# A change to a kernel

A Trainium2 kernel in raw Bass. Each change is traced through the code before it is run; then its result is given, and at the end why.

## The inputs

From the reference program:

~~~python
D_MODEL = 1024
BATCH = 1
SEQ = 256
DEPTH = 1
GRID_W = 64
NA_HEADS = 8
NA_HEAD_DIM = 64
NA_ROWS = 8
NA_COLS = 16
SWA_Q_HEADS = 8
SWA_KV_HEADS = 2
SWA_HEAD_DIM = 64
SWA_WINDOW = 128
SWA_BLOCK = 128
ROPE_THETA = 10000.0
N_EXPERTS = 32
TOP_K = 4
D_FF_EXPERT = 1024
SWIGLU_LIMIT = 7.0
SWIGLU_ALPHA = 1.702
EXPERT_BLOCK = 256
RMS_EPS = 1e-5
NA_WIDTH = NA_HEADS * NA_HEAD_DIM
SWA_Q_WIDTH = SWA_Q_HEADS * SWA_HEAD_DIM
SWA_KV_WIDTH = SWA_KV_HEADS * SWA_HEAD_DIM
IN_SIZES = (NA_WIDTH, NA_WIDTH, NA_WIDTH, SWA_Q_WIDTH, SWA_KV_WIDTH, SWA_KV_WIDTH, D_MODEL, D_MODEL)
D_IN = sum(IN_SIZES)
IN_SPLITS = tuple(int(v) for v in np.cumsum(IN_SIZES)[:-1])
kernel_name = 'hybrid_natten_swa_moe_encoder'
_drawn_inputs = setup_inputs
def setup_inputs(seed: int = 0) -> dict:
    key = jax.random.key(seed)
    ks = jax.random.split(key, 18)
    f32 = jnp.float32
    def nrm(k, shape, scale):
        return jax.random.normal(k, shape, f32) * scale
    return {
        'x': nrm(ks[0], (BATCH, SEQ, D_MODEL), 1.0),
        'norm1_g': 1.0 + nrm(ks[1], (DEPTH, D_MODEL), 0.02),
        'w_in': nrm(ks[2], (DEPTH, D_MODEL, D_IN), D_MODEL ** -0.5),
        'b_in': nrm(ks[3], (DEPTH, D_IN), 0.02),
        'na_rpb': nrm(ks[4], (DEPTH, NA_HEADS, 2 * NA_ROWS - 1, 2 * NA_COLS - 1), 0.5),
        'swa_sinks': nrm(ks[5], (DEPTH, SWA_Q_HEADS), 1.0),
        'w_up_a': nrm(ks[6], (DEPTH, NA_WIDTH, D_MODEL), NA_WIDTH ** -0.5),
        'w_up_b': nrm(ks[7], (DEPTH, SWA_Q_WIDTH, D_MODEL), SWA_Q_WIDTH ** -0.5),
        'w_out': nrm(ks[8], (DEPTH, D_MODEL, D_MODEL), D_MODEL ** -0.5),
        'norm2_g': 1.0 + nrm(ks[9], (DEPTH, D_MODEL), 0.02),
        'w_router': nrm(ks[10], (DEPTH, D_MODEL, N_EXPERTS), D_MODEL ** -0.5),
        'b_router': nrm(ks[11], (DEPTH, N_EXPERTS), 0.01),
        'w1': nrm(ks[12], (DEPTH, N_EXPERTS, D_MODEL, 2 * D_FF_EXPERT), D_MODEL ** -0.5),
        'b1': nrm(ks[13], (DEPTH, N_EXPERTS, 2 * D_FF_EXPERT), 0.02),
        'w2': nrm(ks[14], (DEPTH, N_EXPERTS, D_FF_EXPERT, D_MODEL), D_FF_EXPERT ** -0.5),
        'b2': nrm(ks[15], (DEPTH, N_EXPERTS, D_MODEL), 0.02),
        'final_g': 1.0 + nrm(ks[16], (D_MODEL,), 0.02),
    }
def setup_inputs(seed=0):
    import zlib
    import numpy as np
    out = dict(_drawn_inputs(seed))
    spreads = {}
    factors = {'swa_sinks': 64.0,
     'b1': 14.988,
     'b2': 17.365,
     'final_g': 23.39,
     'norm1_g': 3.84,
     'norm2_g': 4.646,
     'b_router': 5.13}
    for name, (base, spread) in spreads.items():
        noise = np.random.default_rng([zlib.crc32(name.encode()), seed]).standard_normal(out[name].shape)
        drawn = base * np.exp(spread * noise) if base else spread * noise
        out[name] = __import__('jax').numpy.asarray(drawn.astype(out[name].dtype))
    for name, factor in factors.items():
        out[name] = (out[name] * factor).astype(out[name].dtype)
    return out
~~~

## The kernel

This version passes the check below. Parts that the changes do not touch are left out, as marked.

~~~python
from contextlib import ExitStack
import numpy as np
import concourse.bass as bass
from concourse import mybir
F32 = mybir.dt.float32
BF16 = mybir.dt.bfloat16
I32 = mybir.dt.int32
ALU = mybir.AluOpType
ACT = mybir.ActivationFunctionType
AX = mybir.AxisListType
P = 128
D = 1024
T = 256
MT = T // P
KD = D // P
GRID_W, ROWS, NA_ROWS, NA_COLS = 64, 4, 8, 16
HEADS, DH = 8, 64
NA_W = HEADS * DH
KV_HEADS = 2
WINDOW = 128
THETA = 10000.0
E, TOPK, FF = 32, 4, 1024
LIMIT, ALPHA, EPS = 7.0, 1.702, 1e-5
D_IN = 3 * NA_W + NA_W + 2 * KV_HEADS * DH + 2 * D
SCALE = DH ** -0.5
CW = 256
SLOT_F = 2048
# ... lines 28 to 36 left out
CAP = 64
PARTS = 3
OVER = 16
OVER_MAX = T * TOPK // (CAP + 1)
NBC = E + OVER
# ... lines 42 to 51 left out
CONST = {}
# ... lines 53 to 57 left out
def shape_constants():
# ... lines 59 to 62 left out
    inv = (THETA ** (-np.arange(half, dtype=np.float32) / half)).astype(np.float32)
# ... lines 64 to 67 left out
    first = np.clip(col - NA_COLS // 2, 0, GRID_W - NA_COLS)[:, None]
# ... lines 69 to 81 left out
class Chain:
    def __init__(self, eng, sem):
        self.eng, self.sem, self.base, self.n = eng, sem, 0, 0
    def link(self, ins):
        ins.then_inc(self.sem, 1)
        self.n += 1
        self.eng.wait_ge(self.sem, self.base + self.n)
def build_block(nc, consts, vec_in, xT_in, norm1_g, w_in, b_in, na_rpb, swa_sinks, w_up_a, w_up_b, w_out,
                norm2_g, w_router, b_router, w1, b1, w2, b2, final_g, out):
    with ExitStack() as ctx:
        def sb(name, shape, dt=F32):
            return ctx.enter_context(nc.sbuf_tensor(name, shape, dt))
        def sem(name):
            return ctx.enter_context(nc.semaphore(name))
        ring = sb("ring", [P, 2 * PAIRS, SLOT_F])
        cst = sb("cst", [P, KEPT_W])
        x2n = sb("x2n", [P, MT, D])
        work = sb("work", [P, 3200])
        pairs = ring[:].rearrange("p (s two) n -> p s (two n)", two=2)
# ... lines 101 to 117 left out
        gate_s, sig_s, xgT = (cut(512 * n, 512) for n in range(3))
# ... lines 119 to 124 left out
        pick = cut(3072, 128).rearrange("p (m s) -> p m s", m=MT)
# ... lines 126 to 152 left out
        vec = sb("vec", [P, n_vec])
# ... lines 154 to 159 left out
        ssq = sb("ssq", [P, 3, MT])
        msq = sb("msq", [P, 3, MT])
        rstd = sb("rstd", [P, 3, MT])
        mx = sb("mx", [P, 2, 2])
        neg_mx = sb("neg_mx", [P, 2, 2])
        den = sb("den", [P, 2, 2])
        e_sink = sb("e_sink", [P, 2, 2])
        logT = cut(2816, T)
        logit = sb("logit", [P, MT, E + 4])
        left_over = sb("left_over", [P, MT, E + 4])
# ... lines 170 to 175 stand in the diff
        place = sb("place", [P, MT, NBC])
        share = sb("share", [P, MT, NBC])
        is_exp = sb("is_exp", [PARTS * E, NBC])
        shareT, placeT = gate_s[:, 0:T], sig_s[0:E, 0:T]
        extra = sb("extra", [E, 4])
        from_j = sb("from_j", [E, OVER])
        sel_off = sb("sel_off", [E, OVER])
        over = sb("over", [E, OVER])
        ctrl = sb("ctrl", [1, OVER + 1], I32)
        b1_pick = sb("b1_pick", [PARTS * E, CAP], BF16)
        bank = ctx.enter_context(nc.psum_tensor("bank", [P, 8, 512], F32))
        quarter = lambda b: bank[:, b, :].rearrange("p (a t) -> p a t", t=P)
        half_ = lambda b: bank[:, b, :].rearrange("p (a t) -> p a t", t=T)
        rank_done, consts_16 = sem("rank_done"), sem("consts_16")
# ... lines 190 to 195 left out
        kept_consts_landed = sem("kept_consts_landed")
# ... lines 197 to 201 left out
        half_used = sem("half_used")
        landed = [sem(f"chunk_landed{n}") for n in range(SLOTS + 1)]
        pair_landed = [[sem(f"pair_landed{par}_{c}") for c in range(W1_CH + W2_CH)] for par in range(2)]
        chunk_used = sem("chunk_used")
# ... lines 206 to 219 left out
        x2T_ready, x2_sq_ready, x2_summed = sem("x2T_ready"), sem("x2_sq_ready"), sem("x2_summed")
        x2_turned, x2n_ready, wr_ready, x2_ssq_done = sem("x2_turned"), sem("x2n_ready"), sem("wr_ready"), sem("x2_ssq_done")
        logT_done, logT_ready, log_done = sem("logT_done"), sem("logT_ready"), sem("log_done")
        top_ready, top_exp, chosen_ready, count_done = sem("top_ready"), sem("top_exp"), sem("chosen_ready"), sem("count_done")
# ... lines 224 to 229 stand in the diff
        scatT_done, scatT_ready, down_ready, scatter_done = sem("scatT_done"), sem("scatT_ready"), sem("down_ready"), sem("scatter_done")
        piece_landed = [sem(f"last_piece_landed{n}") for n in range(8)]
        z_done, square_act, act_out = sem("z_done"), sem("square_act"), sem("act_out")
        y_done, out_ready, out_stored = sem("y_done"), sem("out_ready"), sem("out_stored")
        def C(name):
            at = CONST[name]
            if at.start < KEPT_W:
                return cst[:, at]
            return attn_cst[:, at.start - KEPT_W:at.stop - KEPT_W]
        def slot_of(chunk):
            return (chunk - 1) % SLOTS if chunk else SLOTS
        def landings(chunk):
# ... lines 242 to 247 left out
        def pair_of(par, c):
            return c if par else BLK + c
        BLK = W1_CH + W2_CH
        LISTED = 9
# ... lines 252 to 260 left out
        BS, BT, BO, BK = 3, 5, 7, 3
        BF, BQ, BR = 4, 6, 7
        UPB = [4, 2, 0, 6]
        OUTB = [2, 3, 0]
        FIRST = [slice(0, 2), slice(2, 4), slice(4, KD)]
        BG, BU, BX, BH = 0, 1, 2, 3
        BY, LOG, LOGN, SSQ, RANK = 4, 1, 2, 0, 2
        def bcast(v, at, n):
            return bass.AP(v.tensor, at, [[0, P], [1, n]])
        def w_block(c, kh, a):
            w = ring[:, slot_of(c), :].rearrange("p (k n) -> p k n", n=CW)
            return w[:, 4 * kh:4 * kh + 4, a * P:(a + 1) * P]
        def h_block(kh, m):
# ... lines 274 to 279 stand in the diff
        @block.sync
        def _(sp):
            for n, ks in enumerate(FIRST):
                cols = slice(ks.start * CW, ks.stop * CW)
                sp.dma_start(xT[:, ks, :], xT_in[:, ks, :]).then_inc(xT_landed[n], 16)
# ... lines 285 to 293 left out
            def load_chunk(blk, c, par, used):
                sp.wait_ge(chunk_used, used)
                sp.dma_start(pairs[:, pair_of(par, c), :], pair_source(blk, c)).then_inc(pair_landed[par][c], 16)
            def pair_source(e, c, cols=slice(0, PAIR_F)):
                w, at = (w1, c) if c < W1_CH else (w2, c - W1_CH)
                return w[bass.ds(e, 1), :, at, cols].rearrange("e p n -> p (e n)")
            def load_half(blk, c, par, part, landed):
                cols = slice(part * SLOT_F, (part + 1) * SLOT_F)
                sp.dma_start(pairs[:, pair_of(par, c), cols], pair_source(blk, c, cols)).then_inc(landed, 16)
            for n in range(1, PRE):
                if n == SLOTS + 1:
                    load_chunk(0, 0, 0, 1)
                if n > SLOTS:
                    sp.wait_ge(chunk_used, n - SLOTS + 1)
                sp.dma_start(ring[:, slot_of(n), :], chunk_source(n)).then_inc(landed[slot_of(n)], 16)
                if n == 2:
                    sp.dma_start(attn_cst, consts[:, KEPT_W:]).then_inc(consts_landed, 16)
                    sp.dma_start(cst[:, P:], consts[:, P:KEPT_W]).then_inc(kept_consts_landed, 16)
# ... lines 312 to 333 left out
            sp.wait_ge(chunk_used, outp + 3)
            load_half(1, 5, 1, 0, half_landed[0])
            sp.wait_ge(chunk_used, PRE)
            load_half(1, 5, 1, 1, pair_landed[1][5])
            load_half(0, 5, 0, 0, pair_landed[0][5])
            for c in range(BLK):
# ... lines 340 to 342 left out
                sp.wait_ge(half_used, SPLIT.index(c) + 1)
                load_half(2, c, 0, 0, half_landed[2 + SPLIT.index(c)])
                sp.wait_ge(chunk_used, PRE + c + 1)
# ... lines 346 to 354 left out
            for c in range(BLK):
                if c == W1_CH:
                    sp.wait_ge(chunk_used, (E - 4) * BLK + PRE + BLK)
# ... lines 358 to 362 left out
                sp.wait_ge(chunk_used, (E - 3) * BLK + PRE + c + 1)
                for n, cols in LAST_CUTS[c]:
                    sp.dma_start(pairs[:, pair_of(1, c), cols], pair_source(E - 1, c, cols)).then_inc(piece_landed[n], 16)
            sp.wait_ge(chunk_used, PRE + (E - 1) * BLK + 1)
# ... lines 367 to 377 left out
            for m in range(MT):
                sp.wait_ge(out_ready, m + 1)
                sp.dma_start(out[0, m * P:(m + 1) * P, 0:512], x2n[:, m, 0:512]).then_inc(out_stored, 16)
            sp.wait_ge(out_stored, 2 * 16 * MT)
        @block.gpsimd
        def _(pool):
# ... lines 384 to 386 left out
            def power(n, tiles, count):
                pool.wait_ge(msq_ready, count)
                pool.tensor_tensor(rstd[:, n, tiles], msq[:, n, tiles], minus_half[:, tiles], ALU.pow).then_inc(rstd_ready, 1)
# ... lines 390 to 392 left out
            for hd in range(HEADS):
                v = na_bias[:, hd, :].rearrange("p (a c) -> p a c", c=GRID_W)
                mask = C("na_mask").rearrange("p (o c) -> p o c", o=1).to_broadcast([P, DR, GRID_W])
                pool.tensor_tensor(v, v, mask, ALU.add).then_inc(masked_bias, 1)
            pool.wait_ge(kept_consts_landed, 16)
            pool.tensor_copy(before_16[:], C("before")).then_inc(consts_16, 1)
            pool.memset(ones_16[:], 1.0).then_inc(consts_16, 1)
            def weight_sums(c):
                n, s = c - SEVEN_C, w_sums[:, c % 2]
                pool.wait_ge(landed[slot_of(c)], landings(c))
                if n >= 2:
                    pool.wait_ge(chunk_used, c - 1)
                pool.tensor_tensor(s[:, 0], w_block(c, 0, 0), w_block(c, 0, 1), ALU.subtract).then_inc(w_sum_ready, 1)
                pool.wait_ge(w_sum_ready, 4 * n + 1)
                pool.tensor_tensor(w_block(c, 0, 1), w_block(c, 0, 1), w_block(c, 1, 1), ALU.add).then_inc(w_sum_ready, 1)
# ... lines 408 to 418 left out
        def _(pe):
            def project_first():
# ... lines 421 to 429 left out
                last.then_inc(chunk_used, 1)
            def sum_squares():
                pe.wait_ge(ones_set, 1)
                pe.wait_ge(sq_sum_ready, 1)
                for m in range(MT):
                    last = pe.matmul(bank[:, BQ, m:m + 1], sq_sum[:, m * P:(m + 1) * P], ones[:, 0:1], start=True, stop=True)
                last.then_inc(ssq_done, 1)
# ... lines 437 to 445 left out
            def gate_products(c, part):
# ... lines 447 to 455 left out
                if part == 0:
                    pe.wait_ge(landed[slot_of(c)], landings(c))
# ... lines 458 to 466 left out
                else:
# ... lines 468 to 470 left out
                    product(dst[:, 2, :], s[:, 2], h_block(1, 1)).then_inc(chunk_used, 1)
            def project(c, turned):
# ... lines 473 to 475 left out
                pe.wait_ge(landed[slot_of(c)], landings(c))
# ... lines 477 to 500 left out
                last.then_inc(chunk_used, 1)
# ... lines 502 to 557 left out
            for n in range(N_UP):
# ... lines 559 to 568 left out
                pe.wait_ge(landed[slot_of(c)], landings(c))
# ... lines 570 to 573 left out
                last.then_inc(chunk_used, 1)
            def out_block(b, ks):
                c = N_IN + N_UP + b // 2
                w = ring[:, slot_of(c), :].rearrange("p (k n) -> p k n", n=CW)
                if ks[0] == 0:
                    pe.wait_ge(landed[slot_of(c)], landings(c))
                    if b >= 3:
                        pe.wait_ge(x2T_ready, b - 2)
                for k in ks:
                    if b < 3 and k in (0, 4):
                        pe.wait_ge(merged_ready, 2 if b == 2 else k // 4 + 1)
                    last = pe.matmul(half_(OUTB[b % 3])[:, 0, :], w[:, k, b % 2 * P:(b % 2 + 1) * P], merged[:, k, :],
                                     start=k == 0, stop=k == KD - 1)
                if ks[-1] == KD - 1:
                    last.then_inc(chunk_used if b % 2 else out_block_done, 1)
            def turn_x2(b):
                pe.wait_ge(x2T_ready, b + 1)
                for m in range(MT):
                    last = pe.matmul(bank[:, BY + 2 * m + b // 4, b % 4 * P:(b % 4 + 1) * P], xT[:, b, m * P:(m + 1) * P],
                                     C("ident"), start=b % 4 == 0, stop=False, skip_group_check=True)
                if b % 4 == 3:
                    last.then_inc(x2_turned, 1)
            def router_product(half):
                pe.wait_ge(wr_ready, 1)
                pe.wait_ge(x2T_ready, 4 * half + 4)
                for g in range(4):
                    last = pe.matmul(bank[E * g:E * (g + 1), LOG, 0:T], wr[:, 4 * half + g, :], xT[:, 4 * half + g, :],
                                     start=half == 0, stop=half == 1)
                if half:
                    last.then_inc(logT_done, 1)
            first, second = list(range(0, 4)), list(range(4, KD))
            out_block(0, first)
# ... lines 606 to 617 stand in the diff
                    last = pe.matmul(bank[:, SSQ, m:m + 1], sq_tile(b)[:, m * P:(m + 1) * P], ones[:, 0:1],
# ... lines 619 to 627 stand in the diff
            pe.wait_ge(logT_ready, 1)
            for m in range(MT):
                last = pe.matmul(bank[:, LOGN, m * E:(m + 1) * E], logT[:, m * P:(m + 1) * P], C("fold"),
                                 start=True, stop=True)
            last.then_inc(log_done, 1)
            for b in range(KD - 3, KD):
                turn_x2(b)
            parts = [(BG, 0), (BG, 1), (BU, 0), (BU, 1)]
            def add_b1(b, first=False):
                pe.wait_ge(b1_pick_ready, b + 1)
                if not first:
                    pe.wait_ge(scatT_ready, b + 1)
                for q, (bk, a) in enumerate(parts):
                    pe.matmul(bank[CAP * a:CAP * (a + 1), bk, :], b1_pick[:], b1_parts[:, q * 512:(q + 1) * 512],
                              start=True, stop=False)
            pe.wait_ge(b1_split, 1)
            pe.wait_ge(msq_ready, 2)
            add_b1(0, first=True)
            pe.wait_ge(chosen_ready, 1)
            pe.wait_ge(consts_16, 2)
            pe.matmul(bank[:, RANK, 0:E], before_16[:], chosen[:, 0, :], start=True, stop=True)
# ... lines 649 to 658 stand in the diff
                        last = pe.matmul(bank[CAP * a:CAP * (a + 1), BX, :], pick[:, m, :],
                                         x2n[:, m, a * 512:(a + 1) * 512], start=m == 0, stop=m == 1)
                if MT - 1 in tiles:
                    last.then_inc(xg_done, 1)
            def turn(dst, src, n, done):
                for j in range(n):
                    last = pe.transpose(quarter(dst)[:, j, :], src(j), C("ident"))
                last.then_inc(done, 1)
            turn_gathered = lambda: turn(BX, lambda j: xg[:, j * P:(j + 1) * P], 4, xgT_done)
            def add_b2():
                pe.wait_ge(b2_landed, 16)
                for m in range(MT):
                    for a in range(2):
                        pe.matmul(bank[:, BY + 2 * m + a, :], shareT[b2_rows, m * P:(m + 1) * P],
# ... lines 673 to 689 stand in the diff
                        pe.matmul(bank[:, BH, m * OVER:(m + 1) * OVER], placeT[:, tok], over[:], start=True, stop=False)
                        pe.matmul(bank[:, BH, m * OVER:(m + 1) * OVER], ones[0:E, :], sel_off[:], start=False, stop=True)
                        pe.matmul(bank[:, BH, (2 + m) * OVER:(3 + m) * OVER], shareT[0:E, tok], over[:], start=True, stop=True)
                    pe.matmul(bank[0:PARTS * E, BH, 6 * OVER:7 * OVER], C("groups")[0:E, :], over[:], start=True, stop=True)
                    pe.matmul(bank[0:1, BH, 4 * OVER:5 * OVER], C("expert")[0:E, :], over[:], start=True, stop=True)
                    pe.matmul(bank[0:1, BH, 5 * OVER:5 * OVER + 1], extra[:, 0:1], ones[0:E, 0:1],
                              start=True, stop=True).then_inc(list_done, 1)
            def scatter(closes=False):
                for m in range(MT):
                    for a in range(2):
                        rows = slice(CAP * a, CAP * (a + 1))
                        last = pe.matmul(bank[:, BY + 2 * m + a, :], scatT[rows, m * P:(m + 1) * P], down_s[rows, :],
                                         start=False, stop=closes, skip_group_check=True)
                    if closes:
# ... lines 704 to 719 stand in the diff
                        pe.wait_ge(pair_landed[par][k // 2], landings)
                    at = k % 2 * SLOT_F
                    kT = xgT[:, (k % 4) * P + k // 4 * CAP:(k % 4) * P + (k // 4 + 1) * CAP]
                    for q, (bk, a) in enumerate(parts):
                        last = pe.matmul(bank[CAP * a:CAP * (a + 1), bk, :], kT,
                                         pairs[:, pair_of(par, k // 2), at + q * 512:at + (q + 1) * 512],
                                         start=False, stop=k == D // P - 1)
                        if (k, q) == (D // P - 1, 1):
# ... lines 728 to 735 stand in the diff
                            add_b2()
            def turn_hidden(b, to):
                pe.wait_ge(hid_ready, b + 1)
                turn(to, lambda j: hid[:, j * P:(j + 1) * P], 4, hidT_done)
# ... lines 740 to 742 left out
            def scatter_previous(b):
                pe.wait_ge(down_ready, b)
                scatter()
            def gather_next(b, tiles=range(MT)):
# ... lines 747 to 759 stand in the diff
                turn_picked(b)
                if not first:
                    gather_next(b, [1])
                pe.wait_ge(hidT_ready, b + 1)
                inner_product(b, par, landings, range(0, 4), first=first)
                turn_next(b)
                inner_product(b, par, landings, range(4, 8), first=first)
            def inner_product(b, par, landings, fs, hidT=hidT, first=False, landed_at={}, to=BH):
                for f in fs:
# ... lines 769 to 771 left out
                    elif f % 4 == 0:
                        pe.wait_ge(pair_landed[par][c], landings)
                    at = f % 4 * D
                    fT = hidT[:, (f % 4) * P + f // 4 * CAP:(f % 4) * P + (f // 4 + 1) * CAP]
                    for a in range(2):
                        last = pe.matmul(bank[CAP * a:CAP * (a + 1), to, :], fT,
                                         pairs[:, pair_of(par, c), at + a * 512:at + (a + 1) * 512],
                                         start=f == 0, stop=f == FF // P - 1)
                    if f % 4 == 3:
                        last.then_inc(chunk_used, 1)
                    if first and f == 1:
# ... lines 783 to 793 stand in the diff
            with pe.Fori(0, LISTED // 2) as j:
                expert_block(2 * j + 1, 1, j * 16 + 16)
                pe.wait_ge(half_landed[2], 16)
                pe.wait_ge(half_landed[3], 16)
                expert_block(2 * j + 2, 0, j * 16 + 32)
            expert_block(LISTED, 1, LISTED // 2 * 16 + 16, listed=True)
            with pe.Fori(LISTED // 2 + 1, E // 2 - 1) as j:
                for par in range(2):
                    expert_block(2 * j + par, par, j * 16 + 16)
# ... lines 803 to 814 left out
            pe.wait_ge(pair_landed[0][BLK - 1], full)
# ... lines 816 to 823 left out
            with pe.If(n_over > 0):
                pe.wait_ge(down_ready, E)
# ... lines 826 to 832 left out
            pe.wait_ge(down_ready, n_over + E)
# ... lines 834 to 836 left out
        def _(dve):
            ch = Chain(dve, dve_step)
            def norm1():
                dve.wait_ge(vec_landed, 16)
                for n, ks in enumerate(FIRST):
                    dve.wait_ge(xT_landed[n], 16)
                    for k in range(ks.start, ks.stop):
                        g1 = vec[:, D_IN // P + k:D_IN // P + k + 1]
                        dve.tensor_scalar(xg1[:, k, :], xT[:, k, :], g1, None, ALU.mult).then_inc(xg1_ready, 1)
                dve.wait_ge(square_done, 3)
                dve.tensor_reduce(sq_sum, square[:].rearrange("p k t -> p t k"), AX.X, ALU.add).then_inc(sq_sum_ready, 1)
                dve.wait_ge(ssq_done, 1)
                dve.tensor_scalar(msq[:, 0, :], bank[:, BQ, 0:MT], 1.0 / D, EPS, ALU.mult, ALU.add).then_inc(msq_ready, 1)
# ... lines 850 to 855 left out
                dve.wait_ge(xg1_ready, KD)
                ch.link(dve.tensor_copy(kraw[:], half_(BR)[:, 0, :]))
                scale = kraw[:].rearrange("p (o t) -> p o t", o=1).to_broadcast([P, 2, T])
                for k in range(0, KD, 2):
                    dve.tensor_tensor(hT[:, k:k + 2, :], xg1[:, k:k + 2, :], scale, ALU.mult).then_inc(hT_scaled, 2)
            norm1()
            def read_projection(c):
                dve.wait_ge(chunk_used, c + 1)
# ... lines 864 to 895 left out
            def mix_first(c):
# ... lines 897 to 906 left out
                dve.tensor_tensor(gate_of(c, 1, 1), m5, mixed[:, 3], ALU.add).then_inc(gate_part_read, 1)
            def mix_second(c):
                dve.wait_ge(chunk_used, c + 1)
# ... lines 910 to 913 left out
                dve.tensor_tensor(gate_of(c, 0, 1), m3, mixed[:, 2], ALU.add).then_inc(gate_part_read, 1)
            def rotary():
# ... lines 916 to 926 left out
                dve.tensor_tensor(kraw[:], kraw[:], s, ALU.add).then_inc(k_turned, 1)
# ... lines 928 to 931 left out
            def softmax_front(u):
# ... lines 933 to 953 left out
                dve.tensor_scalar(neg_mx[:], mx[:], -1.0, None, ALU.mult).then_inc(max_ready, 1)
            def softmax_back(u):
# ... lines 956 to 959 left out
                if u >= 4:
                    dve.reciprocal(den[:], den[:]).then_inc(den_ready, 1)
                    return
                ch.link(dve.reciprocal(den[:], den[:]))
                for i in range(2):
                    inv = den[:, i, :].rearrange("p (m o) -> p m o", o=1).to_broadcast([P, MT, T])
# ... lines 966 to 999 left out
            def make_b1_pick(col):
                dve.tensor_copy(b1_pick[:], is_exp[:, col].to_broadcast([PARTS * E, CAP])).then_inc(b1_pick_ready, 1)
# ... lines 1002 to 1008 left out
            dve.tensor_tensor(wr, wr, g2.to_broadcast([P, KD, E]), ALU.mult).then_inc(wr_ready, 1)
            for hf in range(2):
# ... lines 1011 to 1013 left out
                dve.wait_ge(chunk_used, N_IN + 2 * hf + 1)
                dve.tensor_tensor(ga, ga, lifted(UPB[2 * hf]), ALU.mult)
                dve.wait_ge(chunk_used, N_IN + 2 * hf + 2)
                ch.link(dve.tensor_tensor(gb, gb, lifted(UPB[2 * hf + 1]), ALU.mult))
                dve.tensor_tensor(ga, ga, gb, ALU.add).then_inc(merged_ready, 1)
            def sum_squares(b):
                dve.wait_ge(x2_sq_ready, b + 1)
                if b > 1:
                    dve.wait_ge(x2_summed, b - 1)
                dve.tensor_tensor(sq_tile(0), sq_tile(0), sq_tile(b), ALU.add).then_inc(x2_summed, 1)
            for b in range(KD):
                if b % 2:
                    dve.wait_ge(chunk_used, N_IN + N_UP + b // 2 + 1)
# ... lines 1027 to 1036 stand in the diff
            dve.tensor_scalar(msq[:, 1, :], bank[:, SSQ, 0:MT], 1.0 / D, EPS, ALU.mult, ALU.add).then_inc(msq_ready, 1)
            dve.wait_ge(rstd_ready, 2)
            dve.wait_ge(log_done, 1)
            for m in range(MT):
                last = dve.scalar_tensor_tensor(out=logit[:, m, 0:E], in0=bank[:, LOGN, m * E:(m + 1) * E],
                                                scalar=rstd[:, 1, m:m + 1], in1=br_b[:], op0=ALU.mult, op1=ALU.add)
            ch.link(last)
# ... lines 1044 to 1050 stand in the diff
                                         imm_value=-UNLISTED)
# ... lines 1052 to 1083 stand in the diff
                dve.tensor_scalar(extra[:, 1:2], count, float(CAP), None, ALU.is_gt)
                ch.link(dve.tensor_scalar(extra[:, 2:3], count, float(2 * CAP), None, ALU.is_gt))
                dve.tensor_scalar(extra[:, 3:4], count, float(3 * CAP), None, ALU.is_gt)
                ch.link(dve.tensor_tensor(extra[:, 1:2], extra[:, 1:2], extra[:, 2:3], ALU.add))
                dve.tensor_tensor(extra[:, 0:1], extra[:, 1:2], extra[:, 3:4], ALU.add).then_inc(extra_ready, 1)
            def list_blocks():
                every = share[:, :, 0:E].rearrange("p m (o e) -> p m o e", o=1).to_broadcast([P, MT, 4, E])
                dve.tensor_copy(share_rep, every)
                dve.wait_ge(start_done, 1)
                ch.link(dve.tensor_copy(extra[:, 1:2], bank[0:E, BH, 0:1]))
                ch.link(dve.tensor_scalar(from_j[:], C("over")[0:E, :], extra[:, 1:2], None, ALU.subtract))
                dve.tensor_scalar(sel_off[:], from_j[:], 0.0, None, ALU.is_ge)
                ch.link(dve.tensor_scalar(over[:], from_j[:], extra[:, 0:1], None, ALU.is_lt))
                ch.link(dve.tensor_tensor(over[:], over[:], sel_off[:], ALU.mult))
                ch.link(dve.tensor_scalar(from_j[:], from_j[:], 1.0, -float(CAP), ALU.add, ALU.mult))
                dve.tensor_tensor(sel_off[:], from_j[:], over[:], ALU.mult).then_inc(tr_ready, 1)
                dve.wait_ge(tr_done, 1)
                dve.tensor_copy(shareT, bank[:, BH, 0:T])
                dve.tensor_copy(placeT, bank[0:E, BH, T:2 * T]).then_inc(tr_ready, 1)
                dve.wait_ge(list_done, 1)
                lists = bank[:, BH, 0:4 * OVER].rearrange("p (a m j) -> p a m j", a=2, m=MT)
                dve.tensor_copy(place[:, :, E:NBC], lists[:, 0])
                dve.tensor_copy(share[:, :, E:NBC], lists[:, 1])
# ... lines 1107 to 1114 stand in the diff
                dve.wait_ge(chunk_used, used)
                dve.wait_ge(scatter_done, b + 1)
                dve.tensor_copy(down_s, bank[:, source, :]).then_inc(down_ready, 1)
            def expert_block(b, listed=False, place_in_order=None):
                one, nxt = bass.ds(b, 1), bass.ds(b + 1, 1)
                outer_used = b * BLK + PRE + W1_CH
                hT_bank, hT_to = BH, hidT
                if place_in_order == 1:
                    outer_used, hT_bank, hT_to = outer_used - 1, BG, xgT
                dve.wait_ge(scatT_done, b + 1)
                for m in range(MT):
                    last = dve.tensor_scalar(pick_g[:, m, :], C("slot"), place[:, m, one], share[:, m, one],
                                             ALU.is_equal, ALU.mult)
                last.then_inc(pick_g_ready, 1)
                dve.wait_ge(xg_done, b + 1)
# ... lines 1130 to 1135 stand in the diff
                dve.wait_ge(gate_done, b + 1)
                dve.tensor_scalar(gate_s, bank[:, BG, :], LIMIT, None, ALU.min).then_inc(gate_ready, 1)
                dve.wait_ge(chunk_used, outer_used)
                ch.link(dve.tensor_scalar(bank[:, BU, :], bank[:, BU, :], LIMIT, -LIMIT, ALU.min, ALU.max))
                dve.wait_ge(gate_ready, b + 1)
                ch.link(dve.scalar_tensor_tensor(out=bank[:, BU, :], in0=bank[:, BU, :], scalar=1.0, in1=gate_s,
                                                 op0=ALU.add, op1=ALU.mult))
                dve.wait_ge(sigm_ready, b + 1)
                dve.tensor_tensor(hid, bank[:, BU, :], sig_s, ALU.mult).then_inc(hid_ready, 1)
# ... lines 1145 to 1173 left out
            def mean_square(m):
                dve.wait_ge(square_act, 2 * m + 2)
                dve.tensor_scalar(msq[:, 2, m:m + 1], ssq[:, 0, m:m + 1], ssq[:, 1, m:m + 1], EPS,
                                  ALU.add, ALU.add).then_inc(msq_ready, 1)
            def scale_out(m):
                dve.wait_ge(rstd_ready, 3 + m)
                dve.wait_ge(z_done, 2 * m + 2)
                dve.tensor_scalar(x2n[:, m, 0:512], x2n[:, m, 0:512], rstd[:, 2, m:m + 1], None,
                                  ALU.mult).then_inc(out_ready, 1)
# ... lines 1183 to 1193 left out
        def _(act):
            act.dma_start(vec[:], vec_in).then_inc(vec_landed, 16)
            act.dma_start(C("ident"), consts[:, CONST["ident"]]).then_inc(ident_landed, 16)
            for n, ks in enumerate(FIRST):
                act.wait_ge(xT_landed[n], 16)
                act.activation(square[:, ks, :], xT[:, ks, :], ACT.Square).then_inc(square_done, 1)
# ... lines 1200 to 1239 left out
            def read_gates(c):
                act.wait_ge(chunk_used, c + 1)
# ... lines 1242 to 1270 left out
            def copy_x2(a):
# ... lines 1272 to 1274 left out
                last.then_inc(x2n_ready, 1)
            for b in range(KD):
                act.wait_ge(x2T_ready, b + 1)
                if b >= 3:
                    act.wait_ge(x2_summed, b - 2)
                act.activation(sq_tile(b), xT[:, b, :], ACT.Square).then_inc(x2_sq_ready, 1)
                if b == 5:
                    copy_x2(0)
            copy_x2(1)
            act.wait_ge(top_ready, 1)
# ... lines 1285 to 1297 stand in the diff
                if not last_one:
                    copy_gathered(b + 1)
                act.wait_ge(scatT_done, b + 2)
                act.wait_ge(scatter_done, b + 1)
# ... lines 1302 to 1305 left out
            expert_block(E - 1, last_one=True)
# ... lines 1307 to 1322 left out
            for m in range(MT):
                act.wait_ge(rstd_ready, 3 + m)
                act.activation(x2n[:, m, 512:D], x2n[:, m, 512:D], ACT.Identity, scale=rstd[:, 2, m:m + 1]).then_inc(act_out, 1)
                act.wait_ge(act_out, m + 1)
                act.dma_start(out[0, m * P:(m + 1) * P, 512:D], x2n[:, m, 512:D]).then_inc(out_stored, 16)
_INS = ["x", "norm1_g", "w_in", "b_in", "na_rpb", "swa_sinks", "w_up_a", "w_up_b", "w_out", "norm2_g",
        "w_router", "b_router", "w1", "b1", "w2", "b2", "final_g"]
def tiles_of(inputs):
# ... lines 1331 to 1343 left out
    vec = np.concatenate([np.asarray(inputs[n])[0] for n in ("b_in", "norm1_g", "norm2_g")])
# ... lines 1345 to 1366 left out
~~~

## The check

Each version is built for the chip and then run in the instruction-level simulator with its race detector on. The run must end, and the outputs must be finite and agree with the reference within bounds. A version can fail by a data race, a semaphore race, a deadlock, NaN or inf, wrong values, a read of memory that it has not written, or a refusal by the build. The simulator fills memory that was never written with NaN and refuses most reads of bytes that still belong to an earlier tile. The race detector takes semaphore waits and drains, with what follows from them, as order. Queue order serves between TensorE's matmuls and transposes, except in the row-tile case below; on another engine it does not order a compute instruction's write after an earlier compute instruction's read, whatever the distance. It also counts as data races, when nothing orders them, two engines on one PSUM bank and 32-partition quadrant, reads included; two matmuls from different row tiles of one tiling mode into one bank and quadrant; and two Pool instructions in which different Q7 cores both read or both write the same 16 partitions, the cores being counted from each operand's start partition. A wait on an engine's compute instruction covers its earlier compute instructions. Most reads of SBUF or PSUM bytes last written under another tensor's name are refused, padding included.

## Change 1, to the kernel above

~~~diff
--- before.py
+++ after.py
@@ -170,6 +170,7 @@
         top8 = sb("top8", [P, MT, 8])
         neg_top = sb("neg_top", [P, MT])
         g_sum = sb("g_sum", [P, MT])
+        rstd_first = sb("rstd_first", [P, MT])
         chosen = sb("chosen", [P, MT, E], BF16)
         before_16 = sb("before_16", [P, P], BF16)
         ones_16 = sb("ones_16", [P, P], BF16)
@@ -224,6 +225,7 @@
         place_ready, extra_ready, start_done = sem("place_ready"), sem("extra_ready"), sem("start_done")
         tr_done, tr_ready, list_done, ctrl_ready = sem("tr_done"), sem("tr_ready"), sem("list_done"), sem("ctrl_ready")
         pick_ready, pick_g_ready, b1_pick_ready = sem("pick_ready"), sem("pick_g_ready"), sem("b1_pick_ready")
+        first_pick_ready, first_xgT_done, first_xgT_ready = sem("first_pick_ready"), sem("first_xgT_done"), sem("first_xgT_ready")
         xg_done, xg_ready, xgT_done, xgT_ready = sem("xg_done"), sem("xg_ready"), sem("xgT_done"), sem("xgT_ready")
         gate_done, gate_ready, sigm_ready, hid_ready = sem("gate_done"), sem("gate_ready"), sem("sigm_ready"), sem("hid_ready")
         hidT_done, hidT_ready = sem("hidT_done"), sem("hidT_ready")
@@ -274,6 +276,8 @@
             return hT[:, 4 * kh:4 * kh + 4, m * P:(m + 1) * P]
         def gate_bank(c, part):
             return (2 * (c - SEVEN_C) + part + 2) % 3
+        def first_xgT(k):
+            return bank[:, (BH, BX)[k % 2], k // 2 * CAP:(k // 2 + 1) * CAP]
         def projected(c, a):
             return half_(BF)[:, 1, :] if (c, a) == (0, 1) else half_(c % 3)[:, a, :]
         block = ctx.enter_context(nc.Block())
@@ -606,12 +610,6 @@
             out_block(1, first)
             out_block(0, second)
             out_block(1, second)
-            for b in range(2, KD):
-                out_block(b, first + second)
-                if b < KD - 1:
-                    turn_x2(b - 2)
-                if b == 5:
-                    router_product(0)
             def square_product(b):
                 pe.wait_ge(x2_sq_ready, b + 1)
                 for m in range(MT):
@@ -619,9 +617,15 @@
                                      start=b == 0 and m == 0, stop=b == KD - 1, skip_group_check=True)
                 if b == KD - 1:
                     last.then_inc(x2_ssq_done, 1)
-            pe.wait_ge(x2_summed, KD - 3)
+            for b in range(2, KD - 1):
+                out_block(b, first + second)
+                turn_x2(b - 2)
+                if b == 5:
+                    router_product(0)
+            out_block(KD - 1, first)
+            pe.wait_ge(x2_summed, KD - 2)
             square_product(0)
-            square_product(KD - 2)
+            out_block(KD - 1, second)
             router_product(1)
             square_product(KD - 1)
             pe.wait_ge(kept_consts_landed, 16)
@@ -649,10 +653,6 @@
             pe.matmul(bank[:, RANK, E:2 * E], ones_16[:], chosen[:, 0, :], start=True, stop=False)
             last = pe.matmul(bank[:, RANK, E:2 * E], before_16[:], chosen[:, 1, :], start=False, stop=True)
             last.then_inc(rank_done, 1)
-            for m in range(MT):
-                last = pe.matmul(bank[0:E, BH, 0:1], chosen[:, m, :], ones_16[:, 0:1],
-                                 start=m == 0, stop=m == 1)
-            last.then_inc(count_done, 1)
             def gather(tiles=range(MT)):
                 for m in tiles:
                     for a in range(2):
@@ -673,17 +673,21 @@
                                   b2_sb[:, a * 512:(a + 1) * 512], start=False, stop=False, skip_group_check=True)
             def list_blocks(step):
                 if step == 0:
+                    pe.wait_ge(down_ready, LISTED)
+                    for m in range(MT):
+                        last = pe.matmul(bank[0:E, BH, 0:1], chosen[:, m, :], ones_16[:, 0:1], start=m == 0, stop=m == 1)
+                    last.then_inc(count_done, 1)
+                if step == 1:
                     pe.wait_ge(extra_ready, 1)
-                    pe.wait_ge(down_ready, LISTED)
                     pe.matmul(bank[0:E, BH, 0:1], C("before")[0:E, 0:E], extra[:, 0:1],
                               start=True, stop=True).then_inc(start_done, 1)
-                if step == 1:
+                if step == 2:
                     pe.wait_ge(tr_ready, 1)
                     for m in range(MT):
                         pe.transpose(bank[:, BH, m * P:(m + 1) * P], share_rep[:, m].rearrange("p r e -> p (r e)"), C("ident"))
                         last = pe.transpose(bank[0:E, BH, (2 + m) * P:(3 + m) * P], place[:, m, 0:E], C("ident"))
                     last.then_inc(tr_done, 1)
-                if step == 2:
+                if step == 3:
                     pe.wait_ge(tr_ready, 2)
                     for m in range(MT):
                         tok = slice(m * P, (m + 1) * P)
@@ -704,16 +708,44 @@
                         last.then_inc(y_done, 1)
                 if not closes:
                     last.then_inc(scatter_done, 1)
-            LIST_K = [2, 4, 6]
+            LIST_K = [1, 2, 4, 6]
             TURN_F = 4
-            def outer_product(b, par, landings, first=False, last_one=False, scatter_at=None, listed=False):
-                if not first:
-                    add_b1(b)
+            def gather_first(k):
+                pe.wait_ge(x2n_ready, k // 4 + 1)
+                if k == 1:
+                    pe.wait_ge(place_ready, 1)
+                for m in range(MT):
+                    if k == 0:
+                        pe.wait_ge((first_pick_ready, pick_ready)[m], 1)
+                    last = pe.matmul(first_xgT(k), x2n[:, m, k * P:(k + 1) * P], pick[:, m, :], start=m == 0, stop=m == 1)
+                last.then_inc(first_xgT_done if k < KD - 1 else xg_done, 1)
+            def outer_first():
+                gather_first(0)
+                for k in range(KD):
+                    if k < KD - 1:
+                        gather_first(k + 1)
+                    pe.wait_ge(first_xgT_ready, k + 1)
+                    if k % 2 == 0:
+                        pe.wait_ge(pair_landed[0][k // 2], 16)
+                    at = k % 2 * SLOT_F
+                    kT = xgT[:, (k % 4) * P + k // 4 * CAP:(k % 4) * P + (k // 4 + 1) * CAP]
+                    for q, (bk, a) in enumerate(parts):
+                        last = pe.matmul(bank[CAP * a:CAP * (a + 1), bk, :], kT,
+                                         pairs[:, pair_of(0, k // 2), at + q * 512:at + (q + 1) * 512],
+                                         start=False, stop=k == KD - 1)
+                        if (k, q) == (KD - 1, 1):
+                            last.then_inc(gate_done, 1)
+                    if k % 2:
+                        last.then_inc(chunk_used, 1)
+                    if k == 0:
+                        last.then_inc(half_used, 1)
+            def outer_product(b, par, landings, last_one=False, scatter_at=None, listed=False):
+                add_b1(b)
                 for k in range(D // P):
                     if k == scatter_at:
                         scatter_previous(b)
                     if k % 4 == 0:
-                        pe.wait_ge(xgT_ready, 2 * b + (k // 4 + 1))
+                        pe.wait_ge(xgT_ready, 2 * b + (k // 4 - 1))
                     if last_one and k // 2 == 3:
                         pe.wait_ge(piece_landed[k - 6], 16)
                     elif k % 2 == 0:
@@ -728,8 +760,6 @@
                             last.then_inc(gate_done, 1)
                     if k % 2:
                         last.then_inc(chunk_used, 1)
-                    if first and k == 0:
-                        last.then_inc(half_used, 1)
                     if listed and k in LIST_K:
                         list_blocks(LIST_K.index(k))
                         if k == LIST_K[-1]:
@@ -747,13 +777,14 @@
                 pe.wait_ge(pick_ready, b + 2)
                 gather(tiles)
             def turn_next(b):
-                pe.wait_ge(xg_ready, b + 2)
+                pe.wait_ge(xg_ready, b + 1)
                 turn_gathered()
             def expert_block(b, par, landings, first=False, listed=False):
-                outer_product(b, par, landings, first, listed=listed)
                 if first:
+                    outer_first()
                     gather_next(b)
                 else:
+                    outer_product(b, par, landings, listed=listed)
                     scatter_previous(b)
                     gather_next(b, [0])
                 turn_hidden(b, BH)
@@ -783,11 +814,6 @@
                         last.then_inc(half_used, 1)
             pe.sem_inc(scatT_done, 1)
             pe.sem_inc(scatter_done, 1)
-            pe.wait_ge(pick_ready, 1)
-            pe.wait_ge(x2n_ready, MT)
-            gather()
-            pe.wait_ge(xg_ready, 1)
-            turn_gathered()
             pe.wait_ge(half_landed[1], 16)
             expert_block(0, 0, 16, first=True)
             pe.wait_ge(half_landed[0], 16)
@@ -1027,10 +1053,10 @@
                 else:
                     dve.wait_ge(out_block_done, b // 2 + 1)
                 dve.tensor_tensor(xT[:, b, :], xT[:, b, :], half_(OUTB[b % 3])[:, 0, :], ALU.add).then_inc(x2T_ready, 1)
-                if 2 <= b < KD - 2:
+                if 2 <= b < KD - 1:
                     sum_squares(b - 1)
                 if b == KD - 2:
-                    sum_squares(b - 1)
+                    sum_squares(b)
             dve.wait_ge(logT_done, 1)
             dve.tensor_copy(logT[:], bank[:, LOG, 0:T]).then_inc(logT_ready, 1)
             dve.wait_ge(x2_ssq_done, 1)
@@ -1044,7 +1070,6 @@
             for m in range(MT):
                 last = dve.max(top8[:, m, :], logit[:, m, 0:E])
             ch.link(last)
-            dve.tensor_scalar(neg_top[:], top8[:, :, 0], -1.0, None, ALU.mult).then_inc(top_ready, 1)
             ch.link(dve.memset(top8[:, :, TOPK:8], UNLISTED))
             for m in range(MT):
                 last = dve.match_replace(out=left_over[:, m, :], in_to_replace=top8[:, m, :], in_values=logit[:, m, :],
@@ -1052,32 +1077,45 @@
             ch.link(last)
             dve.tensor_tensor(chosen[:], left_over[:, :, 0:E], logit[:, :, 0:E], ALU.not_equal).then_inc(chosen_ready, 1)
             dve.wait_ge(chosen_ready, 1)
+            ch.link(dve.tensor_tensor(rstd_first[:], rstd[:, 1, :], chosen[:, :, 0], ALU.mult))
+            dve.wait_ge(rank_done, 1)
+            dve.wait_ge(kept_consts_landed, 16)
+            rank = bank[:, RANK, 0:MT * E].rearrange("p (m e) -> p m e", m=MT)
+            for m in range(MT):
+                dve.tensor_scalar(pick[:, m, :], C("slot")[:, 0:CAP], rank[:, m, 0:1], rstd_first[:, m:m + 1],
+                                  ALU.is_equal, ALU.mult).then_inc((first_pick_ready, pick_ready)[m], 1)
+            dve.tensor_scalar(neg_top[:], top8[:, :, 0], -1.0, None, ALU.mult).then_inc(top_ready, 1)
             ch.link(dve.tensor_scalar(place[:, :, 0:E], chosen[:], 1.0, FAR, ALU.subtract, ALU.mult))
-            dve.wait_ge(rank_done, 1)
-            rank = bank[:, RANK, 0:MT * E].rearrange("p (m e) -> p m e", m=MT)
             dve.tensor_tensor(place[:, :, 0:E], rank, place[:, :, 0:E], ALU.add).then_inc(place_ready, 1)
             dve.wait_ge(place_ready, 1)
-            dve.wait_ge(kept_consts_landed, 16)
             def make_pick(col):
                 for m in range(MT):
                     last = dve.tensor_scalar(pick[:, m, :], C("slot")[:, 0:CAP], place[:, m, col], rstd[:, 1, m:m + 1],
                                              ALU.is_equal, ALU.mult)
                 last.then_inc(pick_ready, 1)
-            make_pick(bass.ds(0, 1))
+            def scale_first(ks):
+                for k in ks:
+                    if k < KD - 1:
+                        dve.wait_ge(first_xgT_done, k + 1)
+                    else:
+                        dve.wait_ge(xg_done, 1)
+                    at = (k % 4) * P + k // 4 * CAP
+                    dve.tensor_scalar(xgT[:, at:at + CAP], first_xgT(k), vec[:, D_IN // P + KD + k:D_IN // P + KD + k + 1], None,
+                                      ALU.mult).then_inc(first_xgT_ready, 1)
             def scale_gathered(b):
-                dve.wait_ge(xgT_done, b + 1)
+                dve.wait_ge(xgT_done, b)
                 g2 = vec[:, D_IN // P + KD:D_IN // P + 2 * KD].rearrange("p (a j) -> p j a", a=2)
                 for a in range(2):
                     cols = lambda v: v.rearrange("p (j a s) -> p j a s", j=4, a=2)[:, :, a, :]
                     dve.tensor_tensor(cols(xgT), cols(bank[:, BX, :]),
                                       g2[:, :, a:a + 1].to_broadcast([P, 4, CAP]), ALU.mult).then_inc(xgT_ready, 1)
-            dve.memset(place[:, :, E:NBC], -1.0)
-            dve.wait_ge(top_exp, 1)
-            ch.link(dve.tensor_tensor(share[:, :, 0:E], share[:, :, 0:E], chosen[:], ALU.mult))
-            ch.link(dve.tensor_reduce(g_sum[:], share[:, :, 0:E], AX.X, ALU.add))
-            ch.link(dve.reciprocal(g_sum[:], g_sum[:]))
-            inv = g_sum[:].rearrange("p (m o) -> p m o", o=1).to_broadcast([P, MT, E])
-            ch.link(dve.tensor_tensor(share[:, :, 0:E], share[:, :, 0:E], inv, ALU.mult))
+            def make_shares():
+                dve.wait_ge(top_exp, 1)
+                ch.link(dve.tensor_tensor(share[:, :, 0:E], share[:, :, 0:E], chosen[:], ALU.mult))
+                ch.link(dve.tensor_reduce(g_sum[:], share[:, :, 0:E], AX.X, ALU.add))
+                ch.link(dve.reciprocal(g_sum[:], g_sum[:]))
+                inv = g_sum[:].rearrange("p (m o) -> p m o", o=1).to_broadcast([P, MT, E])
+                ch.link(dve.tensor_tensor(share[:, :, 0:E], share[:, :, 0:E], inv, ALU.mult))
             def count_blocks():
                 dve.wait_ge(count_done, 1)
                 count = bank[0:E, BH, 0:1]
@@ -1107,8 +1145,10 @@
                 dve.tensor_copy(is_exp[:, E:NBC], bank[0:PARTS * E, BH, 6 * OVER:7 * OVER])
                 dve.tensor_copy(ctrl[:], bank[0:1, BH, 4 * OVER:5 * OVER + 1]).then_inc(ctrl_ready, 1)
                 dve.wait_ge(ctrl_ready, 1)
-            count_blocks()
-            scale_gathered(0)
+            dve.memset(place[:, :, E:NBC], -1.0)
+            scale_first(range(0, 3))
+            make_shares()
+            scale_first(range(3, KD))
             chain = [ch.n]
             STEPS = 2
             def down(b, used, source=BH):
@@ -1130,6 +1170,7 @@
                 make_pick(nxt)
                 if listed:
                     ch.base, ch.n = b * STEPS + chain[0], 0
+                    count_blocks()
                     list_blocks()
                     chain[0] += ch.n
                 ch.base, ch.n = b * STEPS + chain[0], 0
@@ -1285,13 +1326,11 @@
             for m in range(MT):
                 last = act.activation(share[:, m, 0:E], logit[:, m, 0:E], ACT.Exp, bias=neg_top[:, m:m + 1])
             last.then_inc(top_exp, 1)
-            def copy_gathered(b, first=False):
+            def copy_gathered(b):
                 act.wait_ge(xg_done, b + 1)
-                if not first:
-                    act.wait_ge(hid_ready, b)
+                act.wait_ge(hid_ready, b)
                 act.activation(xg, bank[:, BX, :], ACT.Identity).then_inc(xg_ready, 1)
             act.sem_inc(scatT_ready, 1)
-            copy_gathered(0, first=True)
             def expert_block(b, last_one=False):
                 act.wait_ge(gate_ready, b + 1)
                 act.activation(sig_s, gate_s, ACT.Sigmoid, scale=ALPHA).then_inc(sigm_ready, 1)
~~~

### Trace

1. Hunks in order.
- New `rstd_first` [P, MT], three semaphores, and `first_xgT(k)` in bank 3 (`BH`) for even k, bank 2 (`BX`) for odd k.
- PE: `out_block(7)` is split around `square_product(0)`; `square_product(6)` goes; the wait becomes `x2_summed` 6.
- PE: the count matmuls move into `list_blocks(0)`, now four steps at k = 1, 2, 4, 6.
- PE: `gather_first` and `outer_first` replace gather, copy and turn for expert 0; `xgT_ready` and `xg_ready` thresholds drop.
- DVE: six square sums; `pick` for expert 0 comes straight from the rank bank; `neg_top` moves; `scale_first`, `make_shares`, relocated `count_blocks`; `xgT_done` threshold drops.
- ACT: `copy_gathered(0)` is gone.

2. Square sums. DVE at b = 2..6 runs `sum_squares(b - 1)`, giving tiles 1..5, then at b = 6 `sum_squares(6)`. That is six increments, equal to `KD - 2`. PE adds tile 0 and then tile 7, so all eight are counted once. Start is set only at b = 0, m = 0; m = 1 finds its bit cleared and overwrites.
Does ACT overwrite a tile too early? Its b = 7 square waits `x2_summed` 5, as before; tile 6 uses the wait for 4. The body of `sq_tile` is left out, but the existing distance of two is unchanged, and tile 6 is now read by DVE with `x2_sq_ready` 7 awaited.

3. Can the split `out_block(7)` deadlock? PE stalls on `x2_summed` 6 after the first half. DVE at b = 6 needs `out_block_done` 4, from blocks 0, 2, 4, 6, all issued. `sum_squares(6)` needs `x2_sq_ready` 7; ACT squares tile 6 after `x2T_ready` 7 and after `copy_x2(0)`. That copy's waits are left out, but the turns it would want, `turn_x2(0..3)`, were issued by b = 5. No part of this needs the second half of block 7, so it proceeds.
Bank use: block 7 is in `OUTB[1]` = 3, the squares in bank 0. The open group in bank 3 meets no other start. Bank 0 last held block 5, which DVE read before its sixth sum. Closed by `pe.wait_ge(x2_summed, KD - 2)`. Router product 1 still awaits `x2T_ready` 8, now after the second half, which is issued.

4. Expert 0's `pick`. The old value was slot == place, where an unchosen token's place is moved away by `FAR`. The new value is slot == rank, multiplied by `rstd_first` = rstd × chosen, which is zero for unchosen tokens. The values agree. Is the RAW on `rstd_first` covered? It is linked. `rstd` was awaited at `rstd_ready` 2, `chosen` at `chosen_ready`, the rank at `rank_done`, the slot constants at `kept_consts_landed`.
Operand legality: the scalar `rank[:, m, 0:1]` is a PSUM pointer scalar beside an SBUF one, both fp32. The Trainium skill's VectorE page asks that two [P, 1] scalars share a dtype, and the PSUM page says pointer scalars do not count against the one PSUM input. Nothing there forbids it.

5. `neg_top` now follows; `top8[:, :, 0]` is not touched by the memset of columns 4..7. ACT's exp waits `top_ready`, and DVE's `make_shares` waits `top_exp`; ACT needs nothing later from DVE in between. No cycle.

6. Bank 2 is also `RANK`. Could `gather_first(1)` overwrite rank while DVE reads it for `place`? At k == 1 PE does `pe.wait_ge(place_ready, 1)`, and that increment is on the last rank reader. `gather_first(0)` goes to bank 3, free since DVE read block 7, and both pick semaphores are awaited.

7. Trips of `outer_first`.
- k = 0: gather 0 (bank 3), gather 1 (bank 2), wait `first_xgT_ready` 1, multiply into banks 0 and 1.
- k = 1: gather 2 writes bank 3; DVE's read of k = 0 was awaited one trip earlier. Wait 2.
- k = 4: gather 5 (bank 2) after ready 4, so k = 3 is read.
- k = 7: no gather; wait 8.
Thus a write to a bank always follows DVE's read of that bank, and DVE reads k while PE writes k + 1 in the other bank. The start flag clears bits only after the previous column group was both closed and read.
Shapes: stationary `x2n` [128, 128], moving `pick` [128, 64], output [128, 64], columns up to 256. Each feature lands at `(k % 4) * P + k // 4 * CAP`, which is what `kT` reads. The g2 column 34 + 8 + k matches the old rearrangement.
`x2n_ready` 1 for k < 4: is half 0 complete for both m? `x2_turned` fires after turns 0..3 over both m, and `copy_x2(a)` increments once on its last copy; its loop is left out, but columns 0..511 are k = 0..3.

8. Counters: `first_xgT_done` reaches 7, and k = 7 posts `xg_done` 1, which `scale_first` uses. `make_pick(1)` in DVE's block 0 waits `xg_done` 1, so every read of `pick` has ended; it raises `pick_ready` to 2, as `gather_next(0)` wants. That gather into bank 2 follows `first_xgT_ready` 8.
ACT's first copy is block 1: `xg_done` 2, `hid_ready` 1, raising `xg_ready` to 1; `turn_next(0)` waits 1. The turn gives `xgT_done` 1; `scale_gathered(1)` waits 1 and raises `xgT_ready` to 1 and 2; the outer product of block 1 waits 1 and 2. For b = 9 it waits 17 and 18: consistent. The calling lines of `scale_gathered` and the overflow blocks are left out.
`half_used` after k = 0 and `chunk_used` at odd k stay as they were.

9. Late count. At block 9, k = 1, PE awaits `down_ready` 9, so bank 3 has been drained of block 8. The count writes column 0; DVE reads it, posts `extra_ready`; at k = 2 PE overwrites it only after that wait. k = 4 waits `tr_ready` 1, k = 6 waits 2, and the lists follow. `chosen` and `ones_16` have their own tensors. DVE reaches `count_blocks` after `xg_done` 10 and `make_pick`, both supplied in block 8. In `list_blocks` the overwrite of `extra[:, 1:2]` follows `start_done`, itself after `extra_ready`.
Chain: base is set at 9·2 + `chain[0]` before `count_blocks`, whose two links enter `chain[0] += ch.n`. The first `chain` holds the links of `make_shares` and `rstd_first`. Counts agree.

10. Removed waits: ACT's wait on `xg_done` 1 is gone, but its next access to `sig_s` waits `gate_ready` 1, later than everything. The first write of `xgT` into `work` follows PE's reads of earlier contents in order, through `first_xgT_done`. New storage is eight bytes a partition before padding.

11. No fault emerges. The riskiest new access is the alternating PSUM gather, bank 2 included; `pe.wait_ge(place_ready, 1)` and the per-k `pe.wait_ge(first_xgT_ready, k + 1)` close it. The remaining doubt is the PSUM pointer scalar and the omitted callers. The forecast is a pass.

Verdict before the run: it passes the check (chance of passing: 84 in 100).

### Result

The version passed the check.

## Why change 1 passed

A near version failed with a data race:

~~~text
PsumBankConflict: PSUM bank conflict (core 0): DVE READ(bank) and the earlier PE WRITE(bank) both use PSUM bank 2, partitions 0-31, and nothing orders them: the earlier instruction is PE instruction #651 and engine DVE is only synchronized with PE instructions through #649.
Prior Instruction I-1308 :  PE Matmult out=[dt.float32@bank_set+1088:[[4096, 32], [1, 1]]] in=[dt.bfloat16@ones_16_set:[[128, 128], [1, 1]], dt.bfloat16@chosen_set+32:[[64, 128], [1, 32]]] start_tensor_calc=False stop_tensor_calc=True tile_size=(128, 32) tile_position=(0, 0)  update:S[count_done]++1
[cut]
~~~

From that version to this one (the hunks that bear on the fault; 3 others are left out):

~~~diff
--- before.py
+++ after.py
@@ -268,5 +268,4 @@
         BG, BU, BX, BH = 0, 1, 2, 3
         BY, LOG, LOGN, SSQ, RANK = 4, 1, 2, 0, 2
-        COUNT = 2 * E
         def bcast(v, at, n):
             return bass.AP(v.tensor, at, [[0, P], [1, n]])
@@ -279,5 +278,5 @@
             return (2 * (c - SEVEN_C) + part + 2) % 3
         def first_xgT(k):
-            return bank[:, BH, k * CAP:(k + 1) * CAP]
+            return bank[:, (BH, BX)[k % 2], k // 2 * CAP:(k // 2 + 1) * CAP]
         def projected(c, a):
             return half_(BF)[:, 1, :] if (c, a) == (0, 1) else half_(c % 3)[:, a, :]
@@ -655,8 +654,4 @@
             last = pe.matmul(bank[:, RANK, E:2 * E], before_16[:], chosen[:, 1, :], start=False, stop=True)
             last.then_inc(rank_done, 1)
-            for m in range(MT):
-                last = pe.matmul(bank[0:E, RANK, COUNT:COUNT + 1], chosen[:, m, :], ones_16[:, 0:1],
-                                 start=m == 0, stop=m == 1)
-            last.then_inc(count_done, 1)
             def gather(tiles=range(MT)):
                 for m in tiles:
@@ -679,9 +674,13 @@
             def list_blocks(step):
                 if step == 0:
+                    pe.wait_ge(down_ready, LISTED)
+                    for m in range(MT):
+                        last = pe.matmul(bank[0:E, BH, 0:1], chosen[:, m, :], ones_16[:, 0:1], start=m == 0, stop=m == 1)
+                    last.then_inc(count_done, 1)
+                if step == 1:
                     pe.wait_ge(extra_ready, 1)
-                    pe.wait_ge(down_ready, LISTED)
                     pe.matmul(bank[0:E, BH, 0:1], C("before")[0:E, 0:E], extra[:, 0:1],
                               start=True, stop=True).then_inc(start_done, 1)
-                if step == 1:
+                if step == 2:
                     pe.wait_ge(tr_ready, 1)
                     for m in range(MT):
@@ -710,8 +709,10 @@
                 if not closes:
                     last.then_inc(scatter_done, 1)
-            LIST_K = [2, 4, 6]
+            LIST_K = [1, 2, 4, 6]
             TURN_F = 4
             def gather_first(k):
                 pe.wait_ge(x2n_ready, k // 4 + 1)
+                if k == 1:
+                    pe.wait_ge(place_ready, 1)
                 for m in range(MT):
                     if k == 0:
@@ -1118,5 +1119,5 @@
             def count_blocks():
                 dve.wait_ge(count_done, 1)
-                count = bank[0:E, RANK, COUNT:COUNT + 1]
+                count = bank[0:E, BH, 0:1]
                 dve.tensor_scalar(extra[:, 1:2], count, float(CAP), None, ALU.is_gt)
                 ch.link(dve.tensor_scalar(extra[:, 2:3], count, float(2 * CAP), None, ALU.is_gt))
~~~

Bank 2 serves as both `RANK` and `BX`. After `rank_done`, DVE reads the rank there for `pick` and again for `place`.

In the near version PE went straight from `last.then_inc(rank_done, 1)` to two count matmuls into `bank[0:E, RANK, COUNT:COUNT + 1]`. The message names the second: `bank_set+1088` is 2·512 + 64, so bank 2, column `COUNT`. DVE was synchronized only through #649, likely the `rank_done` matmul, so #651 was unordered with a rank read. Different columns do not help. The message applies the rule per bank and partitions 0-31, and the Trainium skill's PSUM page says the hardware does not arbitrate and colliding reads mostly return wrong data.

The passing version writes the count to bank 3 in `list_blocks(0)`, behind `pe.wait_ge(down_ready, LISTED)`. PE's next bank 2 write after `rank_done` is then `gather_first(1)`, held by `pe.wait_ge(place_ready, 1)`. That increment sits on the last rank reader.

The near `first_xgT` also kept every k in `BH`. With PE one gather ahead of DVE, that likely was a second conflict (not run); `(BH, BX)[k % 2]` alternates the banks.

The trace in hindsight. The forecast was right. Step 6 decided it: bank 2 is also `RANK`, and `pe.wait_ge(place_ready, 1)` holds gather 1. Step 7 closed the other half, the alternation of banks 3 and 2, with correct counts.

One false phrase, in step 9: `xg_done` 10 and `make_pick`, "both supplied in block 8". Only `xg_done` 10 comes from block 8, by `gather_next(8)`; DVE runs `make_pick(nxt)` itself in block 9, just before `count_blocks()`. The order still holds.

Steps 2, 3, 7 and 8 rested partly on left-out lines (`sq_tile`, `copy_x2`, the callers of `scale_gathered`), and step 10 on the cut layout. The pass settles for the build and simulator the PSUM pointer scalar of step 4 and, as far as the run executed them, those callers, not the chip.

To carry over. When a change adds or moves a matmul into a PSUM bank that another engine still reads, find the wait that covers that engine's last read of the bank and quadrant; disjoint columns are not enough.
